# A change to a kernel

A Trainium2 kernel in Tile. Each change is traced through the code before it is run; then its result is given, and at the end why.

## The inputs

From the reference program:

~~~python
D_MODEL = 1024
BATCH = 1
SEQ = 256
DEPTH = 2
CHUNK = 64
N_MEM = 256
ROPE_THETA = 10000.0
LN_EPS = 1e-5
POOL_GROUPS = 4
POOL_GROUP_DIM = 128
POOL_WINDOWS = (2, 4, 8, 16)
POOL_WIDTH = POOL_GROUPS * POOL_GROUP_DIM
ATT_HEADS = 8
ATT_HEAD_DIM = 64
ATT_WIDTH = ATT_HEADS * ATT_HEAD_DIM
IDX_HEADS = 8
IDX_HEAD_DIM = 64
TOPK_MAX = 256
Q_BLOCK = 128
MEM_HEADS = 4
MEM_HEAD_DIM = 128
MEM_WIDTH = MEM_HEADS * MEM_HEAD_DIM
N_BRANCH = 3
BRANCH_WIDTH = 512
IN_WIDTHS = (POOL_WIDTH, ATT_WIDTH, ATT_WIDTH, ATT_WIDTH, IDX_HEADS * IDX_HEAD_DIM,
             IDX_HEAD_DIM, IDX_HEADS, MEM_WIDTH, N_BRANCH * D_MODEL)
D_IN = sum(IN_WIDTHS)
N_EXPERTS = 16
N_GROUPS = 4
EXPERTS_PER_GROUP = N_EXPERTS // N_GROUPS
TOP_K_EXPERTS = 2
GROUP_SCORE_TOPK = 2
D_EXPERT = 512
MOE_BLOCK = 128
DN_ALPHA = (2 * DEPTH) ** 0.25
DN_BETA = (8 * DEPTH) ** -0.25
kernel_name = 'hybrid_pool_dsa_mem_moe_deepnorm'
_drawn_inputs = setup_inputs
def setup_inputs(seed: int = 0) -> dict:
    key = jax.random.key(seed)
    ks = jax.random.split(key, 20)
    f32 = jnp.float32
    nrm = lambda k, shape, scale: jax.random.normal(k, shape, f32) * scale
    return {
        'x': nrm(ks[0], (BATCH, SEQ, D_MODEL), 1.0),
        'mem': nrm(ks[1], (BATCH, N_MEM, D_MODEL), 1.0),
        'positions': jnp.broadcast_to(jnp.arange(SEQ, dtype=jnp.int32)[None], (BATCH, SEQ)),
        'w_in': nrm(ks[2], (DEPTH, D_MODEL, D_IN), D_MODEL ** -0.5),
        'b_in': nrm(ks[3], (DEPTH, D_IN), 0.02),
        'pool_w': nrm(ks[4], (DEPTH, POOL_GROUPS, POOL_GROUP_DIM, POOL_GROUP_DIM), POOL_GROUP_DIM ** -0.5),
        'pool_scale': 1.0 + nrm(ks[5], (DEPTH, POOL_WIDTH), 0.02),
        'w_mem_kv': nrm(ks[6], (DEPTH, D_MODEL, 2 * MEM_WIDTH), D_MODEL ** -0.5),
        'w_br': nrm(ks[7], (DEPTH, N_BRANCH, BRANCH_WIDTH, D_MODEL), DN_BETA * BRANCH_WIDTH ** -0.5),
        'w_out': nrm(ks[8], (DEPTH, D_MODEL, D_MODEL), DN_BETA * D_MODEL ** -0.5),
        'ln1_g': 1.0 + nrm(ks[9], (DEPTH, D_MODEL), 0.02),
        'ln1_b': nrm(ks[10], (DEPTH, D_MODEL), 0.02),
        'w_router': nrm(ks[11], (D_MODEL, N_EXPERTS), D_MODEL ** -0.5),
        'router_bias': nrm(ks[12], (N_EXPERTS,), 0.01),
        'w1': nrm(ks[13], (DEPTH, N_EXPERTS, D_MODEL, D_EXPERT), D_MODEL ** -0.5),
        'w3': nrm(ks[14], (DEPTH, N_EXPERTS, D_MODEL, D_EXPERT), D_MODEL ** -0.5),
        'w2': nrm(ks[15], (DEPTH, N_EXPERTS, D_EXPERT, D_MODEL), DN_BETA * D_EXPERT ** -0.5),
        'ln2_g': 1.0 + nrm(ks[16], (DEPTH, D_MODEL), 0.02),
        'ln2_b': nrm(ks[17], (DEPTH, D_MODEL), 0.02),
    }
def setup_inputs(seed=0):
    import zlib
    import numpy as np
    out = dict(_drawn_inputs(seed))
    spreads = {}
    factors = {'b_in': 3.962, 'pool_scale': 6.046}
    for name, (base, spread) in spreads.items():
        noise = np.random.default_rng([zlib.crc32(name.encode()), seed]).standard_normal(out[name].shape)
        drawn = base * np.exp(spread * noise) if base else spread * noise
        out[name] = __import__('jax').numpy.asarray(drawn.astype(out[name].dtype))
    for name, factor in factors.items():
        out[name] = (out[name] * factor).astype(out[name].dtype)
    return out
~~~

## The kernel

This version passes the check below. Parts that the changes do not touch are left out, as marked.

~~~python
import math
from contextlib import ExitStack
import numpy as np
import concourse.bacc as _bacc
import concourse.bass as bass
import concourse.tile as tile
from concourse import mybir
from concourse.bass_utils import run_bass_kernel_spmd
F32 = mybir.dt.float32
F32R = mybir.dt.float32r
BF = mybir.dt.bfloat16
I32 = mybir.dt.int32
U32 = mybir.dt.uint32
AF = mybir.ActivationFunctionType
OP = mybir.AluOpType
AX = mybir.AxisListType
PSUM = bass.MemoryType.PSUM
D = 1024
T = 256
NL = 2
NE = 16
CAP = 64
ALPHA = float((2 * NL) ** 0.25)
EPS = 1e-5
WINDOWS = (2, 4, 8, 16)
LOOK = 2
BACK = 1.25
POLL = 2
GLIM = 2.6
VLIM = 1.0
TOL = 0.2
R9, R3, R10, R13, R14, R18, R20 = 9, 3, 14, 16, 16, 20, 23
BORD = 0, 1, 2
AFF = 0, 2
PRE = 1
ROPE = 3.0
RJ = 14, 8, 8
MKP = 24, 20, 12
MKJ = (6, 'w1'), (6, 'w3'), (7, 'w1')
KEEP = 1
HOOK = None
C_ID, C_RK, C_I4, C_SGN, C_INVF, C_N = 0, 128, 192, 196, 197, 198
P_BC, P_PS, P_LN, P_RB, P_N = 0, 90, 98, 162, 178
L_WR, L_FIX, L_ONE, L_TRI, L_N = 0, 128, 192, 320, 448
B_IQ, B_Q, B_K, B_MQ, B_U, B_G, B_IKW, NB = 0, 4, 8, 12, 16, 20, 44, 45
class Clock:
    WAIT = 0.15
    SAME = {"P": 0.0, "V": 0.12, "A": 0.12, "G": 0.12}
    def __init__(self):
        self.c = {e: 0.0 for e in "PVAG"}
        self.w, self.r, self.banks, self.psum = {}, {}, {}, set()
    @staticmethod
    def _key(a):
        ap = a.ap
        lo = a.offset % ap[0][0]
        return a.tensor.name, lo, lo + sum((c - 1) * st for st, c in ap[1:]) + 1
    @staticmethod
    def _size(a):
        n = 1
        for _, c in a.ap[1:]:
            n *= c
        return n
    def when(self, a, e):
        n, lo, hi = self._key(a)
        return max([t + (self.WAIT if by != e else self.SAME[e]) for l, h, t, by in self.w.get(n, ()) if l < hi and lo < h], default=0.0)
    def now(self, e):
        return max(self.c[e], self.c["P"])
    def alloc(self, tag, bufs, t):
        b = self.banks.setdefault(tag, [None] * bufs)
        old = b[-bufs]
        n = t.tensor.name
        b.append(n)
        self.psum.add(n)
        self.w[n] = [(0, 1 << 20, self.r.get(old, 0.0), "")]
        return t
    def bank(self, tag, k):
        b = self.banks.get(tag)
        if b is None:
            return 0.0
        bufs = {"pj": 2, "at": 4, "tr": 2}[tag]
        return max(self.r.get(b[len(b) - bufs + i], 0.0) for i in range(k))
# ... lines 82 to 98 left out
    def add(self, e, outs, ins, kind):
        t = self.c[e]
        for a in ins + outs:
            t = max(t, self.when(a, e))
        t += self.cost(e, outs, ins, kind)
        self.c[e] = t
        for a in ins:
            n = a.tensor.name
            self.r[n] = max(self.r.get(n, 0.0), t)
        for a in outs:
            n, lo, hi = self._key(a)
            self.w[n] = [x for x in self.w.get(n, ()) if not (lo <= x[0] and x[1] <= hi)] + [(lo, hi, t, e)]
class Engine:
    def __init__(self, eng, key, clock):
        self.eng, self.key, self.clock = eng, key, clock
    def __getattr__(self, kind):
        f = getattr(self.eng, kind)
        def call(*args, **kw):
            aps = [a for a in args if hasattr(a, "tensor")]
            outs = [kw[k] for k in ("out", "accum_out") if k in kw]
            if "out" not in kw:
                outs.insert(0, aps.pop(0))
            ins = aps + [v for k, v in kw.items() if k not in ("out", "accum_out") and hasattr(v, "tensor")]
            self.clock.add(self.key, outs, ins, kind)
            r = f(*args, **kw)
            if HOOK is not None:
                HOOK(r, self.key, self.clock.c[self.key], outs[0].tensor.name)
            return r
        return call
def body(tc, out, xT, xtok, memT, pos, cst, par, lay, pw, vb, lnr, wi, wik, wm, wb, wo, w1, w3, w2):
# ... lines 129 to 131 left out
    V, S, G, PE = (Engine(e, k, clk) for e, k in ((nc.vector, "V"), (nc.scalar, "A"), (nc.gpsimd, "G"), (nc.tensor, "P")))
    ctx.enter_context(tc.manual_schedule())
    cp = ctx.enter_context(tc.tile_pool(name="cp", bufs=1))
    slots = ctx.enter_context(tc.tile_pool(name="slots", bufs=1))
    sm = ctx.enter_context(tc.tile_pool(name="sm", bufs=2))
    ps = ctx.enter_context(tc.tile_pool(name="ps", bufs=2, space=PSUM))
    def pj(name):
        return clk.alloc("pj", 2, ps.tile([128, 512], F32, name=name, tag="pj", bufs=2))
    def at(name):
        return clk.alloc("at", 4, ps.tile([128, 512], F32, name=name, tag="at", bufs=4))
    def tr(name):
        return clk.alloc("tr", 2, ps.tile([128, 512], F32, name=name, tag="tr", bufs=2))
    NH = 27
    fl_ = [f"H{i}" for i in range(NH)]
    held = {}
    stream = []
    live = {}
    nxt = [0]
    limit = [0]
    def take(name, shape, dt=F32):
        assert fl_, (name, sorted(held))
        h = fl_.pop(0)
        held[name] = h
        return slots.tile(shape, dt, name=name, tag=h)
    def again(slot, name, shape, dt=F32):
        return slots.tile(shape, dt, name=name, tag=held[slot])
    def pump():
        while nxt[0] < len(stream) and fl_ and len(live) < limit[0]:
            key, shape, src = stream[nxt[0]]
            t = take("ck_" + "_".join(map(str, key)), shape)
            if key == (NL - 1, "w2", NE // 2 - 1, 3):
                for n in range(2):
                    nc.sync.dma_start(t[:, 4 * n:4 * n + 4], src[:, 4 * n:4 * n + 4])
            else:
                nc.sync.dma_start(t, src)
            live[key] = t
            nxt[0] += 1
    def free(*names):
        for n in names:
            fl_.append(held.pop(n))
        pump()
    def ring(n):
        limit[0] = n
        pump()
    def get(*key):
        return live[key]
    def done(*key):
        live.pop(key)
        free("ck_" + "_".join(map(str, key)))
    def done_as(name, *key):
        live.pop(key)
        held[name] = held.pop("ck_" + "_".join(map(str, key)))
    def plan(l):
        def add(key, src, c):
            stream.append(((l,) + key, [128, src.shape[-1] // c, c], src.rearrange("p (k c) -> p k c", c=c)))
# ... lines 187 to 189 left out
        for nm in order:
# ... lines 191 to 213 left out
    C = cp.tile([128, C_N], F32, name="C")
    P = cp.tile([128, P_N], F32, name="P")
    ident = C[:, C_ID:C_ID + 128]
    tri = cp.tile([128, 128], BF, name="tri")
    ones = cp.tile([128, 128], BF, name="ones")
    half = cp.tile([128, 2], F32, name="half")
    gs8 = cp.tile([128, 2, 8], F32, name="gs8")
    Z = {}
    def bc1(a, n):
        return a.rearrange("p (o k) -> p o k", o=1).broadcast_to([128, n, a.shape[-1]])
    def bcl(a, n):
        return a.rearrange("p (k o) -> p k o", o=1).broadcast_to([128, a.shape[-1], n])
    def bias(l, b):
        return P[:, P_BC + l * NB + b:P_BC + l * NB + b + 1]
    def ln_col(l, w, k):
        o = P_LN + (l * 4 + w) * 8 + k
        return P[:, o:o + 1]
    queue = []
    chains = []
    flags = {}
    def run_chains(force=False):
        moved = True
        while moved:
# ... lines 237 to 249 left out
    def chain(g):
        chains.append([g, None])
    def flag(*names):
        return False, lambda: all(n in flags for n in names)
    def rdy(*aps, bank=None, n=1, e="P"):
        return True, lambda: (all(clk.when(a, e) <= clk.now(e) + (e != "P") * TOL for a in aps)
                              and (bank is None or clk.bank(bank, n) + clk.WAIT <= clk.now(e)))
    deferred = []
    def run_deferred():
        while deferred:
            deferred.pop(0)()
    def unit(view, a, b, fn):
        queue.append((first.pop() if first else split(view, a, b), fn))
        run_deferred()
        if len(queue) > LOOK:
            step()
    def step():
        (h, lo), fn = queue.pop(0)
        fn(h, lo)
        run_chains()
    def flush():
        while queue:
            run_deferred()
            step()
        run_deferred()
    def settle(upto=None):
        while chains and upto not in flags:
            n = len(chains), clk.c["P"]
            run_chains()
            if (len(chains), clk.c["P"]) == n:
                k = [c[1] for c in chains]
                run_chains(True)
                if k == [c[1] for c in chains]:
                    assert queue
                    flush()
    def split_x(raw, nm):
        hi = take(nm + "_h", [128, 8, 256], F32R)
        lo = take(nm + "_l", [128, 8, 256], F32R)
        for q in range(4):
            qs = slice(2 * q, 2 * q + 2)
            S.copy(hi[:, qs], raw[:, qs])
            V.tensor_tensor(lo[:, qs], raw[:, qs], hi[:, qs].bitcast(F32), op=OP.subtract)
        return hi, lo
    nsplit = [0]
    nmm = [0]
    def split(view, a, b, e=None):
        t = again(f"sp{nsplit[0] % 3}", "wsp", [128, 2, 1024], F32R)
        hi = t[:, 0, 0:a * b].rearrange("p (a b) -> p a b", b=b)
        lo = t[:, 1, 0:a * b].rearrange("p (a b) -> p a b", b=b)
        S.copy(hi, view)
        nsplit[0] += 1
        fast = clk.c["G"] + 2.3 < clk.c["P"] + GLIM and clk.c["V"] > clk.c["P"] + VLIM
        (e or (G if fast else V)).tensor_tensor(lo, view, hi.bitcast(F32), op=OP.subtract)
        return hi, lo
    def mm3(p, ah, al, bh, bl, first, last):
        PE.matmul(p, ah, bh, start=first, stop=False)
        PE.matmul(p, ah, bl, start=False, stop=False)
        PE.matmul(p, al, bh, start=False, stop=last)
        nmm[0] += 1
        if not last and nmm[0] % POLL == 0:
            run_chains()
    class Late:
        def __getitem__(self, i):
            while "x" not in flags:
                n = len(chains), clk.c["P"]
                run_chains()
                if "x" not in flags and (len(chains), clk.c["P"]) == n:
                    run_chains(True)
            return X["x"][i]
    def unit_cm(l, nm, i, c, x, evac, m=128, last=False):
        ck = get(l, nm, i)
        def fn(h, lo):
            p = pj(nm)[0:m, 0:256]
            for k in range(8):
                mm3(p, h[:, k], lo[:, k], x[0][:, k], x[1][:, k], k == 0, k == 7)
            evac(p)
        unit(ck[:, :, c * m:(c + 1) * m], 8, m, fn)
        if last:
            done(l, nm, i)
    def units_cm4(l, nm, x, evac, which=(0, 1)):
        for i in which:
            for c in range(2):
                def ev(p, b=2 * i + c):
                    evac(b, p)
                    if b == 3:
                        flags[nm] = 1
                unit_cm(l, nm, i, c, x, ev, last=c == 1)
    def units_tm(l, nm, x, evac):
        for hf in range(2):
            ck = get(l, nm, hf)
            box = []
            for u in range(2):
                def fn(h, lo, u=u, hf=hf, box=box):
                    if u == 0:
                        box.extend((at if hf else pj)(nm) for _ in range(2))
                    for i in range(2):
                        for kk in range(4):
                            k = 4 * u + kk
                            xs = slice(i * 128, (i + 1) * 128)
                            mm3(box[i][:, 0:256], x[0][:, k, xs], x[1][:, k, xs], h[:, kk], lo[:, kk], k == 0, k == 7)
                    if u == 1:
                        for i in range(2):
# ... lines 352 to 356 left out
    def swaps(s, t):
        for a, b in ((0, 32), (32, 0), (64, 96), (96, 64)):
            if a < 64:
                S.copy(s[a:a + 32], t[b:b + 32])
            else:
                V.tensor_copy(s[a:a + 32], t[b:b + 32])
                yield
    def rotate(t, s, nb):
        G.tensor_tensor(s, s, bc1(Z["sin"], nb), op=OP.mult)
        V.tensor_tensor(t, t, bc1(Z["cos"], nb), op=OP.mult)
        yield rdy(s, e="V")
        V.tensor_tensor(t, t, s, op=OP.add)
    def rstd_of(mv, meanwhile=None):
        ve = sm.tile([128, 2], F32, name="ve", tag="ve")
        y = sm.tile([128, 2], F32, name="yn", tag="yn")
        z = sm.tile([128, 2], F32, name="zn", tag="zn")
        V.tensor_scalar(ve, mv[:, :, 1], EPS, None, op0=OP.add)
        G.tensor_tensor(y, ve, half[:, 0:2], op=OP.pow)
        V.tensor_scalar(ve, mv[:, :, 1], EPS, -0.5, op0=OP.add, op1=OP.mult)
        if meanwhile is not None:
            meanwhile()
        V.tensor_tensor(z, y, y, op=OP.mult)
        V.tensor_tensor(z, z, ve, op=OP.mult)
        V.scalar_tensor_tensor(y, z, 1.5, y, op0=OP.add, op1=OP.mult)
        return y
    def load_gb(l, w, gb):
        o = (l * 4 + w) * D
        nc.sync.dma_start(gb, bass.AP(tensor=lnr.tensor, offset=lnr.offset + o, ap=[[0, 128], [D, 2], [1, D]]))
        return gb
    def row_pairs(nm, lhs, rhs, i):
        K = 128 * (i + 1)
        done_ = {}
        def box(h):
            if h % 4 == 0:
                for d in range(2):
                    done_[h + d] = at(nm).rearrange("p (a k) -> p a k", k=256)
                for hh in range(h, h + 4):
                    r = slice((hh % 2) * 64, (hh % 2) * 64 + 64)
                    PE.matmul(done_[h + hh % 2][:, (hh - h) // 2, 0:K], lhs[r, hh // 2, i * 128:(i + 1) * 128], rhs(r, hh),
                              start=True, stop=True)
            return done_[h]
        return box
    def spread(l, w, hf, bank):
        p = bank("ln")
        for kk in range(4):
            PE.transpose(p[:, kk * 128:(kk + 1) * 128], ln_col(l, w, 4 * hf + kk).broadcast_to([128, 128]), ident)
        return p
    def warm(n):
        p = at("warm")
        for i in range(n):
            PE.matmul(p.rearrange("p (a b) -> p a b", b=128)[:, 0:2], ones, bc1(ones, 2), start=True, stop=True)
# ... lines 408 to 422 left out
        for _ in range(3):
# ... lines 424 to 446 left out
    def begin_layer(l):
        if l:
            for i in range(3):
                held[f"sp{i}"] = fl_.pop(0)
        return {"mkv": take("mkv", [128, 2, 4, 256])}
    def begin_aux():
        for a in ("aux", "aux2", "aux3"):
            Z[a] = take(a, [128, 2048])
    xt = take("xt", [128, 2, D])
# ... lines 456 to 459 left out
    for hf in range(2):
# ... lines 461 to 463 left out
    live[key] = ck
# ... lines 465 to 474 left out
    rc = cp.tile([128, 2], F32, name="rc")
# ... lines 476 to 487 left out
    for hf in range(2):
# ... lines 489 to 495 left out
    X = {"x": x0}
# ... lines 497 to 511 left out
            V.tensor_copy(tri, Z["aux2"][:, 1536 + L_TRI:1536 + L_TRI + 128])
            flags["tri"] = 1
    def mk_units(l, mem, mkv, which=(0, 1)):
        units_cm4(l, "mk", mem, lambda c, p: S.copy(mkv[:, 0, c], p), which)
    for l in range(NL):
        E, ahead = ahead, {}
        def mem_units():
            mem = E["mem"]
            mkv = E["mkv"]
            if l == 0:
                mk_units(l, mem, mkv)
            mvv = mkv[:, 1].rearrange("p (i a) t -> p i (a t)", i=2)
            units_tm(l, "mv", mem, lambda i, hf, p: S.copy(mvv[:, i, hf * 256:(hf + 1) * 256], p))
# ... lines 525 to 536 left out
        aux, aux2, aux3 = Z["aux"], Z["aux2"], Z["aux3"]
# ... lines 538 to 544 left out
        iw = sm.tile([128, 2, 8], F32, name="iw", tag="iw", bufs=1)
        bmask = [aux[:, 512 + 256 * i:768 + 256 * i] for i in range(2)]
        def c_index():
# ... lines 548 to 566 left out
            for i in range(2):
                K = 128 * (i + 1)
# ... lines 569 to 588 left out
                for r in range(8):
                    m8 = sm.tile([128, 8], F32, name="m8", tag="m8")
# ... lines 591 to 609 left out
        def c_att():
# ... lines 611 to 613 left out
            for i in range(2):
                K = 128 * (i + 1)
                nk = i + 1
                mx = sm.tile([128, 8], F32, name="mx", tag="mx")
                nm = sm.tile([128, 8], F32, name="nm", tag="nm")
                su = sm.tile([128, 8], F32, name="su", tag="su")
# ... lines 620 to 669 left out
        def c_mem():
# ... lines 671 to 679 left out
            for i in range(2):
                ts_ = slice(i * 128, (i + 1) * 128)
                mx = sm.tile([128, 4], F32, name="mmx", tag="mmx")
                nm = sm.tile([128, 4], F32, name="mnm", tag="mnm")
                su = sm.tile([128, 4], F32, name="msu", tag="msu")
# ... lines 685 to 757 left out
        wrg = aux2[:, 1536:1664].rearrange("p (k e) -> p k e", e=16)
        wc = sm.tile([128, 32], F32, name="wc", tag="wc", bufs=1)
# ... lines 760 to 776 left out
        def ev_bias(t, b0):
            return lambda c, p: S.activation(t[:, c], p, AF.Identity, bias=bias(l, b0 + c))
        units_cm4(l, "iq", x, ev_bias(iq, B_IQ))
        def ev(p):
            S.activation(ikw, p, AF.Identity, bias=bias(l, B_IKW)[0:72])
            flags["ikw"] = 1
# ... lines 783 to 803 left out
        def gate(n, c):
            return gt[n][:, c]
# ... lines 806 to 826 left out
                    def ev(p, n=n, c=2 * cp_ + c):
                        raw = "att" not in flags or "memo" not in flags
                        S.activation(gate(n, c), p, AF.Identity if raw else AF.Sigmoid, bias=bias(l, B_G + 8 * n + c))
                        if raw:
                            raws.append(8 * n + c)
# ... lines 832 to 836 left out
        for at_, n in enumerate(BORD):
            for u in range(4):
                ck = get(l, "wb", 2 * at_ + u // 2)
                def fb(h, lo, at_=at_, n=n, u=u):
# ... lines 841 to 843 left out
                    if at_ == 2 and u % 2 == 0:
                        mg.append(take(f"mg_{u // 2}", [128, 2, 4, 256], F32R))
                        ring(R14)
                    p = (pj if u % 2 else tr)("wb").rearrange("p (a t) -> p a t", t=256)
                    for a in range(2):
                        for k in range(4):
# ... lines 850 to 856 left out
                    if at_ == 2:
                        V.tensor_tensor(m, m, t, op=OP.add)
                        def fin():
                            ms = slice(2 * (u % 2), 2 * (u % 2) + 2)
                            h, lo = mg[u // 2][:, 0, ms], mg[u // 2][:, 1, ms]
                            S.copy(h, m)
                            V.tensor_tensor(lo, m, h.bitcast(F32), op=OP.subtract)
                        deferred.append(fin)
                    if u == 3 and at_ < 2:
                        free(names[n], *[f"g{n}"] * (at_ == 1))
                unit(ck[:, :, 256 * (u % 2):256 * (u % 2) + 256], 4, 256, fb)
                if u % 2:
                    done(l, "wb", 2 * at_ + u // 2)
        st = sm.tile([128, 2, 4, 6], F32, name="st", tag="st", bufs=1)
        po = {}
        lg = []
        def router(g):
            def go():
                nT = aux2[:, 512 * (g % 3):512 * (g % 3) + 512].rearrange("p (k t) -> p k t", t=256)
                if g < 3:
                    yield rdy(xt[:, :, g * 256:(g + 1) * 256], bank="tr")
                p = tr("xtr")
                for i in range(2):
                    for kk in range(2):
                        k = 2 * g + kk
                        PE.transpose(p[:, kk * 256 + i * 128:kk * 256 + (i + 1) * 128],
                                     xt[:, i, k * 128:(k + 1) * 128], ident)
                if g < 3:
                    yield rdy(p, e="A")
                S.copy(nT.rearrange("p k t -> p (k t)"), p)
                if g < 3:
                    yield rdy(nT)
                if not lg:
                    lg.extend(pj("rt")[:, 0:16] for _ in range(2))
                for k in (2 * g, 2 * g + 1):
                    for i in range(2):
                        PE.matmul(lg[i], nT[:, k - 2 * g, i * 128:(i + 1) * 128], wrg[:, k], start=k == 0, stop=k == 7)
            return go()
        for g, kq in ((0, 0), (1, 0), (0, 1), (1, 1), (2, 0), (2, 1), (3, 0), (3, 1)):
            ck = get(l, "wo", g)
            def fo(h, lo, g=g, kq=kq):
                if (g, kq) == (0, 0):
                    run_deferred()
                    free(names[BORD[2]], f"g{BORD[0]}", f"g{BORD[2]}")
                    ring(R18)
                if kq == 0:
                    po[g] = [at("wo") for _ in range(2)]
                for i in range(2):
                    p = po[g][i][:, 0:256]
                    for kk in range(4):
                        k = 4 * kq + kk
                        ts_ = slice(i * 128, (i + 1) * 128)
                        mm3(p, mg[kq][:, 0, kk, ts_], mg[kq][:, 1, kk, ts_], h[:, kk], lo[:, kk], k == 0, k == 7)
                    if kq == 1:
                        xs = xt[:, i, g * 256:(g + 1) * 256]
                        V.scalar_tensor_tensor(xs, xs, ALPHA, p, op0=OP.mult, op1=OP.add)
                        V.bn_stats(st[:, i, g], xs)
                if kq == 1 and g < 3:
                    chain(router(g))
            unit(ck[:, 4 * kq:4 * kq + 4], 4, 256, fo)
            if kq == 1:
                done(l, "wo", g)
        flush()
        settle()
        free("sp0", "sp1", "sp2", "mg_0", "mg_1")
        ring(R20)
        list(router(3))
        held["xg"] = held.pop("aux2")
        mv = sm.tile([128, 2, 2], F32, name="mvar", tag="mvar")
        for i in range(2):
            V.bn_aggr(mv[:, i], st[:, i])
        nm = sm.tile([128, 2], F32, name="nmean", tag="mnm")
        nb = sm.tile([128, 2], F32, name="nb", tag="msu")
        lt = sm.tile([128, 2, 16], F32, name="lt", tag="r_a", bufs=1)
        def centred():
            V.tensor_scalar(nm, mv[:, :, 0], -1.0, None, op0=OP.mult)
            for i in range(2):
                V.scalar_tensor_tensor(lt[:, i], wc[:, 0:16], nm[:, i:i + 1], lg[i], op0=OP.mult, op1=OP.add)
        y = rstd_of(mv, centred)
        nh = [take("nh_h", [128, 2, D], F32R), take("nh_l", [128, 2, D], F32R)]
        warm(27)
        def rt(shape, name, dt=F32, tag=None):
            return sm.tile(shape, dt, name=name, tag=tag or "r_" + name, bufs=1)
        sco = rt([128, 2, 16], "sco", tag="wc")
        for i in range(2):
            V.scalar_tensor_tensor(lt[:, i], lt[:, i], y[:, i:i + 1], wc[:, 16:32], op0=OP.mult, op1=OP.add)
        V.tensor_tensor(nb, nm, y, op=OP.mult)
        S.activation(sco, lt, AF.Sigmoid)
        for i, h in ((0, 0), (1, 0), (0, 1), (1, 1)):
            cs = slice(h * 512, (h + 1) * 512)
            for dst in (nh[0], xt) if h == 0 else (nh[0],):
                S.activation(dst[:, i, cs], xt[:, i, cs], AF.Identity, bias=nb[:, i:i + 1], scale=y[:, i:i + 1])
            if h == 0:
                G.tensor_tensor(nh[1][:, i, cs], xt[:, i, cs], nh[0][:, i, cs].bitcast(F32), op=OP.subtract)
        bi = rt([128, 2, 16], "bi", tag="r_a")
        V.tensor_tensor(bi, sco, bc1(P[:, P_RB:P_RB + 16], 2), op=OP.add)
# ... lines 953 to 959 left out
        t1 = sm.tile([128, 8], F32, name="t1", tag="m8")
        t2 = sm.tile([128, 8], F32, name="t2", tag="mx")
# ... lines 962 to 970 left out
        ne = sm.tile([128, 2, 4], F32, name="ne", tag="su")
# ... lines 972 to 982 left out
        V.tensor_scalar(mb, val, float(np.float32(2.0e38)), None, op0=OP.is_equal)
# ... lines 984 to 993 left out
        gsl = sm.tile([128, 8], F32, name="gsl", tag="nm")
# ... lines 995 to 998 left out
        PT, PQ = {}, {}
        ppt = [sm.tile([128, 2, 256], F32R, name="Pq", tag="pq", bufs=1)]
        def slot():
            ppt.append(ppt.pop(0))
            return ppt[-1]
        def onehot(qd):
            Pq = PQ[qd] = slot()
            for i in range(2):
                V.tensor_tensor(Pq[:, i].rearrange("p (e r) -> p e r", r=64), bc1(C[:, C_RK:C_RK + 64], 4),
                                bcl(rkm[:, i, 4 * qd:4 * qd + 4], 64), op=OP.is_equal)
        def gather(qd, banks, c0=0, c1=8):
            Pq = PQ[qd]
            for c in range(c0, c1):
                o = banks[c % 2]("gx")[:, 0:256]
                for i in range(2):
                    for hl in range(2):
                        PE.matmul(o, nh[hl][:, i, c * 128:(c + 1) * 128], Pq[:, i],
                                  start=i == 0 and hl == 0, stop=i == 1 and hl == 1)
                if (c < 4 if qd == 0 else c % 2 == 0):
                    S.activation(xg[:, c], o, AF.Identity, bias=ln_col(l, 1, c), scale=ln_col(l, 0, c))
                else:
                    V.tensor_scalar(xg[:, c], o, ln_col(l, 0, c), ln_col(l, 1, c), op0=OP.mult, op1=OP.add)
        def gates_moe():
            tmp = sco
            V.tensor_tensor(tmp, mb, sco, op=OP.mult)
            ws = sm.tile([128, 2], F32, name="ws", tag="zn")
# ... lines 1025 to 1031 left out
            cm = sm.tile([128, 1], F32, name="cm", tag="ve")
            V.tensor_reduce(cm, rkv[:, 2], axis=AX.X, op=OP.max)
            V.tensor_scalar(fl, cm[0:1], float(CAP), None, op0=OP.is_gt)
        def slot_gates(qd):
            Pq = PQ[qd]
            p = pj("gs")
            for jj in range(2):
                for i in range(2):
                    PE.matmul(p[:, jj * 32:(jj + 1) * 32], Pq[:, i, jj * 128:(jj + 1) * 128],
                              Gs[0][:, i].rearrange("p h e -> p (h e)"), start=i == 0, stop=i == 1)
            for jj in range(2):
                j = 2 * qd + jj
                for a in range(2):
                    r, o = slice(64 * a, 64 * a + 64), jj * 32 + 2 * j + a
                    V.tensor_reduce(gsl[r, j:j + 1], p[r, o:o + 17:16], axis=AX.X, op=OP.add)
        def placement(qd):
            Pq = PQ.pop(qd)
            p = tr("pt")
            for jj in range(2):
                for i in range(2):
                    PE.transpose(p[:, jj * 256 + i * 128:jj * 256 + (i + 1) * 128],
                                 Pq[:, i, jj * 128:(jj + 1) * 128].bitcast(F32), ident)
            t = slot()
            V.tensor_copy(t, p.rearrange("p (j t) -> p j t", t=256))
            PT[qd] = t
        def overflow(acc):
            v_ = nc.values_load(fl[0:1, 0:1], min_val=0, max_val=1)
            with tc.If(v_ > 0):
# ... lines 1060 to 1068 left out
                for e in range(NE):
                    for f in range(4):
# ... lines 1071 to 1098 left out
                        for i in range(2):
                            for hf in range(2):
                                PE.matmul(acc[i][hf], ht[:, i * 128:(i + 1) * 128], w2t[:, hf * 512:(hf + 1) * 512],
                                          start=False, stop=False)
        acc = []
        def combine(j, yt, hf):
            if not acc:
                acc.extend([at("acc"), at("acc")] for _ in range(2))
            for i in range(2):
                for hl in range(2):
                    PE.matmul(acc[i][hf], PT[j // 2][:, j % 2, i * 128:(i + 1) * 128], yt[:, hl],
                              start=j == 0 and hl == 0, stop=j == NE // 2 - 2 and hl == 1)
                if j == NE // 2 - 2:
                    xs = xt[:, i, hf * 512:hf * 512 + 512]
                    V.scalar_tensor_tensor(xs, xs, ALPHA, acc[i][hf], op0=OP.mult, op1=OP.add)
        def combine_last(yt, a, b):
            for i in range(2):
                p = at("cb")[:, 0:b - a]
                sel = PT[3][:, 1, i * 128:(i + 1) * 128]
                if yt.dtype == F32:
                    PE.matmul(p, sel.bitcast(F32), yt[:, 0, a:b], start=True, stop=True)
                else:
                    for hl in range(2):
                        PE.matmul(p, sel, yt[:, hl, a:b], start=hl == 0, stop=hl == 1)
                V.tensor_tensor(xt[:, i, a:b], xt[:, i, a:b], p, op=OP.add)
        def scaled(j, yt, p, a, b):
            S.activation(yt[:, 0, a:b], p, AF.Copy, scale=gsl[:, j:j + 1])
            if yt.dtype == F32R:
                V.scalar_tensor_tensor(yt[:, 1, a:b], p, gsl[:, j:j + 1], yt[:, 0, a:b].bitcast(F32),
                                       op0=OP.mult, op1=OP.subtract)
        def stats(a, b):
            for q in range(a // 256, b // 256):
                for i in range(2):
                    V.bn_stats(st2[:, i, q], xt[:, i, q * 256:q * 256 + 256])
        def early_mem(j, nm):
            if l + 1 == NL:
# ... lines 1135 to 1153 left out
        for j in range(NE // 2):
            qd, jj = j // 2, j % 2
            if j == NE // 2 - 1:
                st2 = sm.tile([128, 2, 4, 6], F32, name="st2", tag="st", bufs=1)
# ... lines 1158 to 1163 left out
            def affine(hf, w):
                p = spread(l, w, hf, pj)
                for i in range(2):
                    xs = xt[:, i, hf * 512:hf * 512 + 512]
                    V.tensor_tensor(xs, xs, p, op=(OP.mult, OP.add)[w])
# ... lines 1169 to 1204 left out
            def rest():
                if jj == 0 and j:
                    slot_gates(qd)
                    placement(qd)
                if 0 < j and jj == 0 and qd < 3:
                    onehot(qd + 1)
                if jj == 1 and qd < 3:
                    gather(qd + 1, (tr, pj))
            if early:
                rest()
# ... lines 1215 to 1221 left out
            if j == 0:
                slot_gates(0)
            p = tr("ht")
            for f in range(4):
                PE.transpose(p[:, f * 128:(f + 1) * 128], sil[:, f * 128:(f + 1) * 128], ident)
            S.copy(hid[:, 0:256], p[:, 0:256])
            V.tensor_copy(hid[:, 256:512], p[:, 256:512])
            if not early:
                rest()
            hT = hid.rearrange("p (f s) -> p f s", s=128)
            if j == NE // 2 - 1:
                y7 = take("yt7", [128, 2, D], F32 if tail else F32R)
            if j == 0:
                ring(NH if l + 1 == NL else NH - 5)
            if j < NE // 2 - 1:
                yp = [pj("y"), pj("y")]
                for f in range(4):
                    for hf in range(2):
# ... lines 1240 to 1242 left out
                    if j == 0 and f == 3:
                        done_as("yt", l, "w2", j, f)
                        yt = again("yt", "yt", [128, 4, 512], F32R)
                        ppt.extend(yt[:, i].rearrange("p (i t) -> p i t", t=256) for i in (2, 3))
                        ppt.append(ppt.pop(0))
                    elif j == NE // 2 - 3 and f == 3:
                        done_as("xt", l, "w2", j, f)
                    else:
                        done(l, "w2", j, f)
                scaled(j, yt, yp[0], 0, 512)
                if j == 0:
                    placement(0)
                    onehot(1)
                prev = (j, yp[1])
                if j == NE // 2 - 2:
                    overflow(acc)
                    ring(NH if l + 1 == NL else RJ[2])
                    if l + 1 == NL:
                        held["gb"] = held.pop("nh_h")
                    else:
                        free("nh_h")
# ... lines 1264 to 1267 left out
                continue
            pieces = [(0, 512), (512, 768)] + ([(768, 896), (896, 1024)] if tail else [(768, 1024)])
            for n, (lo_, hi_) in enumerate(pieces):
                p = (tr if n >= 2 else pj)("y")[:, 0:hi_ - lo_]
                for f in range(4):
                    q = f // 2 if n == 0 else min(n, 2) + 1
                    for a in range(2):
                        w = get(l, "w2", j, q)
                        if n == 0:
                            w = w[:, 4 * a + 2 * (f % 2):4 * a + 2 * (f % 2) + 2].rearrange("p k c -> p (k c)")
                        elif hi_ - lo_ == 128:
                            w = w[:, 4 * (n - 2) + 2 * a + f // 2, 128 * (f % 2):128 * (f % 2) + 128]
                        else:
                            w = w[:, 4 * a + f]
                        PE.matmul(p[a * 64:(a + 1) * 64], hT[:, f, a * 64:(a + 1) * 64], w, start=f == 0, stop=f == 3)
                    if f % 2 == 1 and n == 0 or f == 3 and n and hi_ % 256 == 0:
                        done(l, "w2", j, q)
                scaled(j, y7, p, lo_, hi_)
                if n == 1:
                    combine_last(y7, 0, 512)
                    stats(0, 512)
                if n == 2 and tail:
                    combine_last(y7, 512, 768)
                    stats(512, 768)
        free("hs")
        if l + 1 == NL:
            free("yt")
        mv2 = sm.tile([128, 2, 2], F32, name="mvar2", tag="mvar")
        nb2 = sm.tile([128, 2], F32, name="nb2", tag="msu")
        def finish_stats():
            for i in range(2):
                V.bn_aggr(mv2[:, i], st2[:, i])
            y2 = rstd_of(mv2)
            V.scalar_tensor_tensor(nb2, mv2[:, :, 0], -1.0, y2, op0=OP.mult, op1=OP.mult)
            return y2
        if l + 1 < NL:
            def next_x(l=l, y7=y7):
                for q in (2, 3):
                    yield rdy(y7[:, 1, q * 256:q * 256 + 256], bank="at", n=2)
                    combine_last(y7, q * 256, q * 256 + 256)
                    stats(q * 256, q * 256 + 256)
                free("yt7", "yt")
                y2 = finish_stats()
                yield rdy(y2)
                V.tensor_scalar(xt[:, 0], xt[:, 0], mv2[:, 0, 0:1], y2[:, 0:1], op0=OP.subtract, op1=OP.mult)
                S.activation(xt[:, 1], xt[:, 1], AF.Identity, bias=nb2[:, 1:2], scale=y2[:, 1:2])
                xr = take("xraw", [128, 8, 256])
                hi = take("x_h", [128, 8, 256], F32R)
                lo = take("x_l", [128, 8, 256], F32R)
                def parts(k):
                    qs = slice(k - 1, k + 1)
                    S.copy(hi[:, qs], xr[:, qs])
                    V.tensor_tensor(lo[:, qs], xr[:, qs], hi[:, qs].bitcast(F32), op=OP.subtract)
                for k2 in range(4):
                    yield rdy(xt, bank="at")
                    p = at("xtr").rearrange("p (k t) -> p k t", t=256)
                    for kk in range(2):
                        for i in range(2):
                            k = 2 * k2 + kk
                            PE.transpose(p[:, kk, i * 128:(i + 1) * 128], xt[:, i, k * 128:(k + 1) * 128], ident)
                    k = 2 * k2
                    S.activation(xr[:, k], p[:, 0], AF.Identity, bias=ln_col(l, 3, k), scale=ln_col(l, 2, k))
                    V.tensor_scalar(xr[:, k + 1], p[:, 1], ln_col(l, 2, k + 1), ln_col(l, 3, k + 1), op0=OP.mult, op1=OP.add)
                    if k2:
                        parts(2 * k2 - 1)
                parts(7)
                X["x"] = (hi, lo)
                free("xraw")
                flags["x"] = 1
                gb = load_gb(l, 2, take("gb", [128, 2, D]))
                for i in range(2):
                    for o, op in ((0, OP.mult), (1, OP.add)):
                        yield True, lambda t=clk.c["P"] + 9.0: clk.c["P"] >= t
                        G.tensor_tensor(xt[:, i], xt[:, i], gb[:, o], op=op)
                free("gb")
            chain(next_x())
        else:
            for a in (768, 896):
                combine_last(y7, a, a + 128)
            stats(768, 1024)
            y2 = finish_stats()
            def block(i, hf):
                return xt[:, i, hf * 512:hf * 512 + 512], gb[:, 0, hf * 512:hf * 512 + 512], gb[:, 1, hf * 512:hf * 512 + 512]
            def store(i, hf):
                nc.sync.dma_start(out[0, i * 128:(i + 1) * 128, hf * 512:(hf + 1) * 512], block(i, hf)[0])
            for i, hf in ((1, 0), (0, 1), (1, 1)):
                xs = block(i, hf)[0]
                S.activation(xs, xs, AF.Identity, bias=nb2[:, i:i + 1], scale=y2[:, i:i + 1])
            for i, hf, e in ((0, 0, None), (1, 0, G), (0, 1, V), (1, 1, V)):
                xs, g_, b_ = block(i, hf)
                if e is None:
                    V.scalar_tensor_tensor(xs, xs, mv2[:, i, 0:1], g_, op0=OP.subtract, op1=OP.mult)
                    V.scalar_tensor_tensor(xs, xs, y2[:, i:i + 1], b_, op0=OP.mult, op1=OP.add)
                else:
                    e.tensor_tensor(xs, xs, g_, op=OP.mult)
                    e.tensor_tensor(xs, xs, b_, op=OP.add)
            for i, hf in ((0, 0), (0, 1), (1, 0), (1, 1)):
                store(i, hf)
    ctx.close()
def constants():
    c = np.zeros((128, C_N), np.float32)
    p = np.arange(128)
    c[:, C_ID:C_ID + 128] = np.eye(128)
    c[:, C_RK:C_RK + 64] = np.arange(64) - 1024
    c[:, C_I4:C_I4 + 4] = np.arange(4)
    c[:, C_SGN] = np.where(p % 64 < 32, -1.0, 1.0)
    inv = (10000.0 ** (-np.arange(32) / 32.0)).astype(np.float32)
    c[:, C_INVF] = inv[p % 32]
    return c
def layer_constants(w_router):
    c = np.zeros((128, L_N), np.float32)
    p = np.arange(128)
    c[:, L_WR:L_WR + 128] = kmajor(w_router)
    t = np.arange(16)
    for g, w in enumerate(WINDOWS):
        c[:, L_FIX + 16 * g:L_FIX + 16 * g + 16] = (np.float32(w) / np.minimum(t + 1, w).astype(np.float32))
    c[:, L_ONE:L_ONE + 128] = 1.0
    c[:, L_TRI:L_TRI + 128] = p[:, None] < p[None, :]
    return c
def kmajor(w):
    return np.ascontiguousarray(w.reshape(-1, 128, w.shape[-1]).transpose(1, 0, 2)).reshape(128, -1)
def kernel(x, mem, positions, w_in, b_in, pool_w, pool_scale, w_mem_kv, w_br, w_out, ln1_g, ln1_b,
           w_router, router_bias, w1, w3, w2, ln2_g, ln2_b):
    A = lambda a: np.asarray(a)
# ... lines 1392 to 1430 left out
    last = arr["w2"][:, -1]
# ... lines 1432 to 1435 left out
    aps = {n: nc.dram_tensor(n, a.shape, mybir.dt.from_np(a.dtype), kind="ExternalInput").ap() for n, a in arr.items()}
    o = nc.dram_tensor("out_0_dram", (1, T, D), F32, kind="ExternalOutput").ap()
# ... lines 1438 to 1442 left out
~~~

## The check

Each version is built for the chip and then run in the instruction-level simulator with its race detector on. The run must end, and the outputs must be finite and agree with the reference within bounds. A version can fail by a data race, a semaphore race, a deadlock, NaN or inf, wrong values, a read of memory that it has not written, or a refusal by the build. The simulator fills memory that was never written with NaN and refuses most reads of bytes that still belong to an earlier tile. Tile gives a tile its slot at its first write; tiles of one tag take their slots in the order in which the code first writes them, while other ready work may be reordered; a deadlock over slots is found when the kernel is built.

## Change 1, to the kernel above

~~~diff
--- before.py
+++ after.py
@@ -38,6 +38,7 @@
 MKP = 24, 20, 12
 MKJ = (6, 'w1'), (6, 'w3'), (7, 'w1')
 KEEP = 1
+EARLY = 1
 HOOK = None
 C_ID, C_RK, C_I4, C_SGN, C_INVF, C_N = 0, 128, 192, 196, 197, 198
 P_BC, P_PS, P_LN, P_RB, P_N = 0, 90, 98, 162, 178
@@ -366,17 +367,22 @@
         V.tensor_tensor(t, t, bc1(Z["cos"], nb), op=OP.mult)
         yield rdy(s, e="V")
         V.tensor_tensor(t, t, s, op=OP.add)
-    def rstd_of(mv, meanwhile=None):
+    def rstd_of(mv, meanwhile=()):
+        meanwhile = list(meanwhile)
+        def spare():
+            if meanwhile:
+                meanwhile.pop(0)()
         ve = sm.tile([128, 2], F32, name="ve", tag="ve")
         y = sm.tile([128, 2], F32, name="yn", tag="yn")
         z = sm.tile([128, 2], F32, name="zn", tag="zn")
         V.tensor_scalar(ve, mv[:, :, 1], EPS, None, op0=OP.add)
         G.tensor_tensor(y, ve, half[:, 0:2], op=OP.pow)
         V.tensor_scalar(ve, mv[:, :, 1], EPS, -0.5, op0=OP.add, op1=OP.mult)
-        if meanwhile is not None:
-            meanwhile()
+        spare()
         V.tensor_tensor(z, y, y, op=OP.mult)
+        spare()
         V.tensor_tensor(z, z, ve, op=OP.mult)
+        spare()
         V.scalar_tensor_tensor(y, z, 1.5, y, op0=OP.add, op1=OP.mult)
         return y
     def load_gb(l, w, gb):
@@ -868,8 +874,20 @@
                 if u % 2:
                     done(l, "wb", 2 * at_ + u // 2)
         st = sm.tile([128, 2, 4, 6], F32, name="st", tag="st", bufs=1)
+        mv = sm.tile([128, 2, 2], F32, name="mvar", tag="mvar")
         po = {}
         lg = []
+        last = {}
+        def router_last(i):
+            nT = aux2[:, 0:512].rearrange("p (k t) -> p k t", t=256)
+            p = tr("xtr") if i else pj("xtr")
+            for kk in range(2):
+                PE.transpose(p[:, kk * 128:kk * 128 + 128], xt[:, i, (6 + kk) * 128:(7 + kk) * 128], ident)
+            S.copy(nT[:, :, i * 128:(i + 1) * 128], p[:, 0:256].rearrange("p (k t) -> p k t", t=128))
+            def go():
+                for k in (6, 7):
+                    PE.matmul(lg[i], nT[:, k - 6, i * 128:(i + 1) * 128], wrg[:, k], start=False, stop=k == 7)
+            return go
         def router(g):
             def go():
                 nT = aux2[:, 512 * (g % 3):512 * (g % 3) + 512].rearrange("p (k t) -> p k t", t=256)
@@ -907,10 +925,15 @@
                         k = 4 * kq + kk
                         ts_ = slice(i * 128, (i + 1) * 128)
                         mm3(p, mg[kq][:, 0, kk, ts_], mg[kq][:, 1, kk, ts_], h[:, kk], lo[:, kk], k == 0, k == 7)
+                        if (g, kq, i, kk) == (3, 1, 1, EARLY):
+                            settle()
+                            last[0] = router_last(0)
                     if kq == 1:
                         xs = xt[:, i, g * 256:(g + 1) * 256]
                         V.scalar_tensor_tensor(xs, xs, ALPHA, p, op0=OP.mult, op1=OP.add)
                         V.bn_stats(st[:, i, g], xs)
+                        if g == 3:
+                            V.bn_aggr(mv[:, i], st[:, i])
                 if kq == 1 and g < 3:
                     chain(router(g))
             unit(ck[:, 4 * kq:4 * kq + 4], 4, 256, fo)
@@ -920,19 +943,15 @@
         settle()
         free("sp0", "sp1", "sp2", "mg_0", "mg_1")
         ring(R20)
-        list(router(3))
+        last[0]()
+        router_last(1)()
         held["xg"] = held.pop("aux2")
-        mv = sm.tile([128, 2, 2], F32, name="mvar", tag="mvar")
-        for i in range(2):
-            V.bn_aggr(mv[:, i], st[:, i])
         nm = sm.tile([128, 2], F32, name="nmean", tag="mnm")
         nb = sm.tile([128, 2], F32, name="nb", tag="msu")
         lt = sm.tile([128, 2, 16], F32, name="lt", tag="r_a", bufs=1)
-        def centred():
-            V.tensor_scalar(nm, mv[:, :, 0], -1.0, None, op0=OP.mult)
-            for i in range(2):
-                V.scalar_tensor_tensor(lt[:, i], wc[:, 0:16], nm[:, i:i + 1], lg[i], op0=OP.mult, op1=OP.add)
-        y = rstd_of(mv, centred)
+        def centred(i):
+            return lambda: V.scalar_tensor_tensor(lt[:, i], wc[:, 0:16], nm[:, i:i + 1], lg[i], op0=OP.mult, op1=OP.add)
+        y = rstd_of(mv, (lambda: V.tensor_scalar(nm, mv[:, :, 0], -1.0, None, op0=OP.mult), centred(0), centred(1)))
         nh = [take("nh_h", [128, 2, D], F32R), take("nh_l", [128, 2, D], F32R)]
         warm(27)
         def rt(shape, name, dt=F32, tag=None):
~~~

### Trace

1. Hunks in order.
   - `EARLY = 1` is a new constant, an index for `kk`.
   - `rstd_of` takes a sequence of callables and pops one after each of three vector steps. It touches `ve`, `yn`, `zn`.
   - `mv` (tag `mvar`, `[128, 2, 2]`) is created before the wo units. The dict `last` is new.
   - `router_last(i)` is new: a PSUM tile from `pj` for i = 0 and from `tr` for i = 1, two transposes of `xt`, a copy to `aux2[:, 0:512]`, then matmuls into `lg[i]`.
   - In `fo`, at (3, 1, 1, 1), `settle()` and `router_last(0)` run. `bn_aggr` per i moves in at g = 3.
   - After `ring(R20)`, `last[0]()` and `router_last(1)()` replace `list(router(3))`.
   - `centred` becomes three callables writing `nm`, `lt[:, 0]`, `lt[:, 1]`.

2. `rstd_of`, by hand. `ve` is written, `G...pow` writes `y`, and `ve` is rewritten. Callable 1 then writes `nm`. `z = y*y`, callable 2 writes `lt[:, 0]` from `nm` and `lg[0]`. `z = z*ve`, callable 3 writes `lt[:, 1]`. Both `lt` writes follow the write of `nm`. The printed second caller, `rstd_of(mv2)`, gets `()`, and `spare` then does nothing. Each `scalar_tensor_tensor` has one PSUM tensor input, `lg[i]`, which is within the one-PSUM-input limit for VectorE. The values are unchanged.

3. `bn_aggr(mv[:, i], st[:, i])` at g = 3, kq = 1. `st[:, i, 0..2]` came from units (0,1), (1,1) and (2,1), and `st[:, i, 3]` comes from the line just above. All four entries exist for this i, under the same name. `mvar` keeps its order: `mvar` first, `mvar2` later in the layer. This place is sound.

4. Does `settle()` inside `fo` find an empty queue and trip `assert queue`? The unit (3, 1) is the last in the list, so `step` has popped it and the queue is empty. The assertion fires only if a forced pass leaves all chains unmoved. The earlier version also called `settle()` right after `flush()`, with an empty queue, and no flag is set in between by the printed part of `fo`. The remaining router generators yield only `rdy` conditions, which are the forceable kind by their leading `True`. The body of `run_chains` is partly left out, so nothing more is claimed. `fo` is not itself a generator, so no generator is re-entered.

5. What does that `settle()` guarantee? Routers 0, 1 and 2 have been traced to their end. Router 0 ran `lg.extend(pj("rt")[:, 0:16] for _ in range(2))`. Two `pj` tiles therefore exist as `lg[0]` and `lg[1]`, first written by the k = 0 matmuls with `start=k == 0`. Their last accesses lie ahead: the k = 6, 7 matmuls and the `centred` reads.

6. Is the data for `router_last(0)` ready? It transposes `xt[:, 0, 768:1024]`. The update of `xt[:, 0, 768:1024]` is issued at the end of the i = 0 trip, before i = 1, kk = 1. The producer is correct, and Tile orders PE behind the vector write. `nT` is `aux2[:, 0:512]`, the region router(0) used and router(3) used too (3 % 3 = 0). Router 0's matmuls on it are older, and the write-after-read is tracked.

7. Can the transposes sit inside the open `po[3][1]` accumulation? That group has its own `at` bank, while the transposes go to another tile. The clearing of written-bits covers only the bank written, so `po[3][1]` keeps its partial sum, as the Trainium skill's PSUM page describes the zero region.

8. Which bank does the new tile get? `p = tr("xtr") if i else pj("xtr")`: i = 0 is false, so `pj("xtr")` is chosen. `pj` is `ps.tile([128, 512], F32, ..., tag="pj", bufs=2)`, 2 KiB per partition, one bank each. The tags sum to 2 + 4 + 2 = 8 banks, all of PSUM, so there is no third `pj` bank.

9. Occupancy of tag `pj` at that moment:
   - slot A: `lg[0]`, live, next access `PE.matmul(lg[0], ..., k=6)`.
   - slot B: `lg[1]`, live, next access its k = 6 matmul.
   - third tile: `xtr`, first written by `PE.transpose(p[:, 0:128], ...)`.
   
   Do any other `pj` tiles come between and shift this? The wo units take `at("wo")`, routers take `tr("xtr")`, and `warm` takes `at`. None intervenes after `lg`, so the third tile finds both slots held, one by `lg[0]` and one by `lg[1]`, which is equally live.

10. Does `lg[0]` get released without the new transpose? Its last users are in `go()`: `PE.matmul(lg[0], nT[:, k - 6, 0:128], wrg[:, k], start=False, ...)`, then `centred(0)`. The matmul reads `nT[:, :, 0:128]`, written by `S.copy(...)` from `p`, whose content comes from the transposes. The transposes wait for a free `pj` slot. The chain is: transpose → release of `lg[0]` → k = 6, 7 matmuls → `S.copy` → transpose. That is a cycle.

11. Would `lg[1]` free first and break the cycle? Its final accesses are `router_last(1)()` and `centred(1)`. Those matmuls are traced after the transposes of `router_last(0)` on the same engine under `manual_schedule`, and PE matmuls start in program order. They also sit behind `last[0]()`, which needs the `S.copy` of the stuck tile. `centred(1)` follows `centred(0)` on VectorE. Slot B cannot free either.

12. Could the `Clock` hide this? `alloc` takes `old = b[-bufs]`, the name of `lg[0]`, and merely copies its last modelled read time. It raises nothing and reserves nothing, so Tile's slot allocation is what meets the cycle.

13. `router_last(1)`: `tr("xtr")` has two slots, and the earlier `tr` tiles end with their copies. `xt[:, 1, 768:1024]` is complete by then. The matmuls finish with k = 7 and `stop=True`. Nothing is wrong here, though it is never reached.

14. Weighing: the statistics, the reordered vector steps and the early `settle()` close. The `pj` request with both `pj` banks held by `lg` does not. It depends on no timing, arises already at l = 0, and is met while slots are assigned, before any value could be wrong. The forecast is a deadlock over PSUM slots, found at build.

Verdict before the run: it deadlocks (chance of passing: 3 in 100).

### Result

The version deadlocked.

~~~text
DeadlockException: Deadlock detected!
Tile xtr_3016 (needed by I-3017, InstMatmult from kernel.py::124) is waiting for a slot of tag 'pj' of pool 'ps' (bufs=2); all of that tag's slots are held by rt_2904, rt_2905.
Tile ck_0_w2_1_1_3031 (needed by I-3032, InstDMACopy from kernel.py::167) is waiting for a slot of tag 'H5' of pool 'slots' (bufs=1); all of that tag's slots are held by wsp_2926.
If the tiles on a line above must be live at the same time, raise bufs= for their tag or give some of them another tag.
  line 1457, in kernel: with tile.TileContext(nc) as tc:
~~~

## Trying a fix

Steps 8 to 11 found it: xtr_3016 is `pj("xtr")`, and rt_2904, rt_2905 are `lg`. The second line follows: wsp_2926 in H5 is likely held by `mm3` matmuls queued behind I-3017. Both passes need `tr`; `pj` would deadlock for i = 1 too, before `centred`.

~~~diff
--- before.py
+++ after.py
@@ -881,5 +881,5 @@
         def router_last(i):
             nT = aux2[:, 0:512].rearrange("p (k t) -> p k t", t=256)
-            p = tr("xtr") if i else pj("xtr")
+            p = tr("xtr")
             for kk in range(2):
                 PE.transpose(p[:, kk * 128:kk * 128 + 128], xt[:, i, (6 + kk) * 128:(7 + kk) * 128], ident)
~~~

Tag `tr` has two slots. After `settle()` every router tile in it has been copied out, and both `router_last` tiles end at their own `S.copy`, so neither waits for `lg`. PSUM stays at eight banks. The `lg` groups keep k in order, and `po[3][1]` keeps its own `at` bank. A second fault could sit in the forced chains of the early `settle()`, whose `run_chains` is partly left out; that seems unlikely. Chance of passing: 90 in 100.

The patched version passed the check.

The pass confirms that neither `router_last` pass needs `pj` for its `xtr` tile, and that the early `settle()` builds; it was not run on a chip. The patch cures the fault, keeping the early pass. "`pj` would deadlock for i = 1 too" is unsupported and untested: of the `lg` tiles `centred(0)` needs only `lg[0]`, finished by `last[0]()`, not by `router_last(1)`. That line already chose `tr` for i = 1, and the run shows only that `tr` is enough for both, so "Both passes need `tr`" overstates.

## Why change 1 failed

The rule comes from the message and the code: a tag has `bufs` slots, and a slot is released only after its tile's last access. A new tile deadlocks when the last accesses of all the holders depend on it. Before the change, `router(3)` took `tr("xtr")` with both `rt` tiles live, and the earlier routers' `tr` tiles end at their `S.copy`, which needs nothing from router 3.

On a chip. The build stops while the instructions are being ordered, so no program exists and nothing reaches a chip.

The trace in hindsight. The forecast of a deadlock at build was right. Steps 9, 10 and 11 decided it, and they hold: the count on the tag and the closed cycle for each slot. Step 8's total of banks recounts correctly. The message's `H5` wait was not foreseen. Step 4 leaned on the partly left-out `run_chains`; the build got past `assert queue`, which settles that doubt for this version. Step 13 said that the earlier `tr` tiles end with copies, but the evacuation of the `wb` tiles is left out. The patched version keeps the early `settle()`, the moved `bn_aggr` and the three callables, and passed with them together; none was run alone.

To carry over. When a change adds a tile to a tag or moves one there, count the tiles of that tag whose last access is still to come against its `bufs`. If they fill it, at least one of them must be able to reach its last access without the new tile, both by data and by the order of the engine's queue.
